# A change to a kernel

A Trainium2 kernel in Tile. Each change is traced through the code before it is run; then its result is given, and at the end why.

## The reference

~~~python
import numpy as np
def setup_inputs():
    B, H, S = (2, 8, 2112)
    max_rel = 16
    return {'logits': np.random.randn(B, H, S, S).astype(np.float32), 'rel_bias': np.random.randn(H, 2 * max_rel + 1).astype(np.float32)}
def reference(logits, rel_bias):
    B, H, S, _ = logits.shape
    max_rel = 16
    pos = np.arange(S)
    rel = pos[:, None] - pos[None, :]
    rel_clipped = np.clip(rel, -max_rel, max_rel) + max_rel
    bias = rel_bias[:, rel_clipped].copy()
    logits = logits + bias[None, :, :, :]
    logits = logits - logits.max(axis=-1, keepdims=True)
    exp = np.exp(logits)
    return (exp / exp.sum(axis=-1, keepdims=True)).astype(np.float32)
import numpy as _np_drawn
_drawn = setup_inputs
def setup_inputs():
    _np_drawn.random.seed(92544728)
    return _drawn()
~~~

## The kernel

This version passes the check below.

~~~python
from contextlib import ExitStack
import concourse.bass as bass
import concourse.tile as tile
from concourse import bass_utils, mybir
from concourse._compat import with_exitstack
FP32 = mybir.dt.float32
I32 = mybir.dt.int32
EXP = mybir.ActivationFunctionType.Exp
ALU = mybir.AluOpType
ENG = mybir.EngineType
@with_exitstack
def kernel_body(
    ctx: ExitStack,
    tc: tile.TileContext,
    logits: bass.AP,
    rel_bias: bass.AP,
    out: bass.AP,
):
    nc = tc.nc
    P = 128
    B, H, S, S2 = logits.shape
    assert S == S2
    MR = 16
    W = 2 * MR + 1
    ROWS = B * H * S // P
    PB = S // ROWS
    assert ROWS * P == B * H * S and PB * ROWS == S and PB == H == 8
    R = 6
    NBUF = 4
    STEP = R * NBUF
    N = ROWS // R
    HALF = R // 2
    assert ROWS % STEP == 0
    MW = S + ROWS - 1
    FW = S + STEP - 1
    BIG = 3.0e38
    io = ctx.enter_context(tc.tile_pool(name="io", bufs=1))
    X = [io.tile([P, R * S], FP32, tag=f"X{b}", name=f"X{b}") for b in range(NBUF)]
    F = io.tile([P, FW], FP32, tag="F", name="F")
    rbS = io.tile([P, W], FP32, tag="rbS", name="rbS")
    nmax = io.tile([P, STEP], FP32, tag="nmax", name="nmax")
    tot = io.tile([P, STEP], FP32, tag="tot", name="tot")
    rec = io.tile([P, STEP], FP32, tag="rec", name="rec")
    ip = io.tile([P, 3, PB], I32, tag="ip", name="ip")
    ps = ctx.enter_context(tc.tile_pool(name="ps", bufs=1, space=bass.MemoryType.PSUM))
    M = ps.tile([P, 4096], FP32, tag="M", name="M")
    def view(t, offset, dims):
        return bass.AP(tensor=t.tensor, offset=t.offset + offset, ap=[[list(t.ap[0])[0], P]] + dims)
    def rows(t, j, n):
        return bass.AP(tensor=t.tensor, offset=t.offset + j * S, ap=[[ROWS * S, P], [1, n * S]])
    with tc.tile_critical(no_gpsimd_drain=True):
        ld = [nc.alloc_semaphore(f"ld{b}") for b in range(NBUF)]
        st = [nc.alloc_semaphore(f"st{b}") for b in range(NBUF)]
        added = nc.alloc_semaphore("added")
        expd = nc.alloc_semaphore("expd")
        scaled = nc.alloc_semaphore("scaled")
        inv = nc.alloc_semaphore("inv")
        rb = nc.alloc_semaphore("rb")
        pre = nc.alloc_semaphore("pre")
        idx = nc.alloc_semaphore("idx")
        dve = nc.alloc_semaphore("dve")
        def take(eng, sem, n):
            eng.wait_ge(sem, n).then_inc(sem, -n)
        def load(j, b):
            nc.sync.dma_start(out=X[b][:, :], in_=rows(logits, j, R)).then_inc(ld[b], 16)
        def store(j, b, s0=0, n=R):
            take(nc.sync, scaled, n)
            nc.sync.dma_start(
                out=rows(out, j + s0, n), in_=X[b][:, s0 * S : (s0 + n) * S]
            ).then_inc(st[b], 16)
        for r in range(R):
            nc.sync.dma_start(
                out=X[0][:, r * S : (r + 1) * S], in_=rows(logits, r, 1)
            ).then_inc(ld[0] if r == R - 1 else pre, 16)
        for n in range(1, NBUF):
            load(n * R, n)
        rbB = view(F, 0, [[1, H * W]])
        nc.scalar.dma_start(
            out=rbB,
            in_=bass.AP(tensor=rel_bias.tensor, offset=rel_bias.offset, ap=[[0, P], [1, H * W]]),
        ).then_inc(rb, 16)
        nc.gpsimd.iota(ip[:, 0], pattern=[[0, PB]], base=0, channel_multiplier=1).then_inc(idx, 1)
        nc.gpsimd.iota(ip[:, 2], pattern=[[1, PB]], base=0, channel_multiplier=0).then_inc(idx, 1)
        v = nc.vector
        done = [0]
        def then(ins):
            done[0] += 1
            ins.then_inc(dve, 1)
        def settle():
            v.wait_ge(dve, done[0])
        SC = H * W
        mask = [F[:, SC + i * PB : SC + (i + 1) * PB] for i in range(9)]
        dp, dh, eq, hm, gt, le, lt, ra, rz = mask
        v.wait_ge(idx, 2)
        then(v.tensor_scalar(out=ip[:, 1], in0=ip[:, 0], scalar1=3, scalar2=7,
                             op0=ALU.logical_shift_right, op1=ALU.bitwise_and))
        settle()
        then(v.tensor_tensor(out=dh, in0=ip[:, 1], in1=ip[:, 2], op=ALU.subtract))
        then(v.tensor_scalar(out=ip[:, 0], in0=ip[:, 0], scalar1=7, scalar2=None, op0=ALU.bitwise_and))
        settle()
        then(v.tensor_tensor(out=dp, in0=ip[:, 0], in1=ip[:, 2], op=ALU.subtract))
        then(v.tensor_scalar(out=hm, in0=dh, scalar1=0.0, scalar2=None, op0=ALU.is_equal))
        settle()
        for m, op in ((eq, ALU.is_equal), (gt, ALU.is_gt), (le, ALU.is_le), (lt, ALU.is_lt)):
            then(v.tensor_scalar(out=m, in0=dp, scalar1=0.0, scalar2=None, op0=op))
        v.wait_ge(rb, 16)
        settle()
        then(v.tensor_tensor(
            out=view(F, 0, [[W, H], [1, W]]), in0=view(F, 0, [[W, H], [1, W]]),
            in1=view(F, SC + 3 * PB, [[1, H], [0, W]]), op=ALU.mult))
        settle()
        then(v.tensor_reduce(out=rbS[:, :], in_=view(F, 0, [[1, W], [W, H]]),
                             axis=mybir.AxisListType.X, op=ALU.add))
        settle()
        low, high = rbS[:, W - 1 : W], rbS[:, 0:1]
        then(v.tensor_scalar(out=ra, in0=gt, scalar1=low, scalar2=None, op0=ALU.mult))
        then(v.tensor_scalar(out=rz, in0=gt, scalar1=low, scalar2=None, op0=ALU.mult))
        then(v.tensor_tensor(
            out=view(F, 0, [[W, PB], [1, W]]), in0=view(F, SC + 2 * PB, [[1, PB], [0, W]]),
            in1=view(rbS, W - 1, [[0, PB], [-1, W]]), op=ALU.mult))
        settle()
        then(v.scalar_tensor_tensor(out=ra, in0=le, scalar=high, in1=ra, op0=ALU.mult, op1=ALU.add))
        then(v.scalar_tensor_tensor(out=rz, in0=lt, scalar=high, in1=rz, op0=ALU.mult, op1=ALU.add))
        settle()
        U = ROWS - 1 - MR
        then(v.tensor_tensor(
            out=view(M, U, [[ROWS, PB], [1, W]]), in0=view(F, 0, [[W, PB], [1, W]]),
            in1=view(F, SC + 8 * PB, [[1, PB], [0, W]]), op=ALU.add))
        then(v.tensor_copy(out=view(M, U + W, [[ROWS, PB], [1, ROWS - W]]),
                           in_=view(F, SC + 7 * PB, [[1, PB], [0, ROWS - W]])))
        then(v.tensor_copy(out=M[:, 0:U], in_=low.to_broadcast([P, U])))
        then(v.tensor_copy(out=M[:, U + PB * ROWS : MW], in_=high.to_broadcast([P, MW - U - PB * ROWS])))
        settle()
        def strip(j):
            v.tensor_copy(out=F[:, :], in_=M[:, bass.ds(ROWS - STEP - j, FW)]).then_inc(dve, 1)
        def add(b):
            take(v, ld[b], 16)
            for r in range(b * R, (b + 1) * R):
                x = X[b][:, (r - b * R) * S : (r - b * R + 1) * S]
                v.tensor_tensor_reduce(
                    out=x, in0=x, in1=F[:, STEP - 1 - r : STEP - 1 - r + S], scale=-1.0, scalar=BIG,
                    op0=ALU.add, op1=ALU.min, accum_out=nmax[:, r : r + 1],
                ).then_inc(added, 1)
        def exps(b):
            for r in range(b * R, (b + 1) * R):
                x = X[b][:, (r - b * R) * S : (r - b * R + 1) * S]
                take(nc.scalar, added, 1)
                nc.scalar.activation(
                    out=x, in_=x, func=EXP, scale=-1.0, bias=nmax[:, r : r + 1],
                    accum_out=tot[:, r : r + 1],
                ).then_inc(expd, 1)
        def scale(b):
            for r0 in range(b * R, (b + 1) * R, HALF):
                take(v, expd, HALF)
                v.reciprocal(out=rec[:, r0 : r0 + HALF], in_=tot[:, r0 : r0 + HALF]).then_inc(inv, 1)
                take(v, inv, 1)
                for r in range(r0, r0 + HALF):
                    x = X[b][:, (r - b * R) * S : (r - b * R + 1) * S]
                    v.tensor_scalar_mul(out=x, in0=x, scalar1=rec[:, r : r + 1]).then_inc(scaled, 1)
        v.sem_inc(dve, -done[0])
        take(v, pre, 16 * (R - 1))
        with nc.Fori(0, ROWS - STEP + 1, STEP, engines=[ENG.DVE]) as j:
            strip(j)
            take(v, dve, 1)
            for b in range(NBUF):
                add(b)
                scale(b)
        with nc.Fori(0, ROWS // STEP, 1, engines=[ENG.Activation]):
            for b in range(NBUF):
                exps(b)
        store(0, 0)
        with nc.Fori(0, ROWS - 2 * STEP + 1, STEP, engines=[ENG.SP]) as j:
            for b in range(NBUF):
                store(j + (b + 1) * R, (b + 1) % NBUF)
                take(nc.sync, st[b], 16)
                load(j + (b + NBUF) * R, b)
        for n in range(N - NBUF + 1, N - 1):
            store(n * R, n % NBUF)
        store((N - 1) * R, (N - 1) % NBUF, 0, HALF)
        store((N - 1) * R, (N - 1) % NBUF, HALF, R - HALF)
        for b in range(NBUF):
            take(nc.sync, st[b], 32 if b == (N - 1) % NBUF else 16)
_INS = ['logits', 'rel_bias']
_OUTS = [((2, 8, 2112, 2112), 'float32')]
def kernel(**inputs):
    import numpy as _np
    import concourse.bacc as _bacc
    import concourse.tile as _tile
    from concourse import mybir as _mybir
    from concourse.bass_utils import run_bass_kernel_spmd as _run
    nc = _bacc.Bacc("TRN2", target_bir_lowering=False, num_devices=1)
    arrays, args = {}, []
    for name in _INS:
        a = _np.ascontiguousarray(inputs[name])
        if a.dtype.kind in "iu":
            a = a.astype(_np.int64)
        arrays[f"in_{name}_dram"] = a
        args.append(nc.dram_tensor(f"in_{name}_dram", a.shape, _mybir.dt.from_np(a.dtype), kind="ExternalInput").ap())
    for i, (shape, dtype) in enumerate(_OUTS):
        dt = _mybir.dt.from_np(_np.dtype(dtype))
        args.append(nc.dram_tensor(f"out_{i}_dram", shape, dt, kind="ExternalOutput").ap())
    with _tile.TileContext(nc) as tc:
        kernel_body(tc, *args)
    r = _run(nc, [arrays], core_ids=[0])
    got = tuple(r.results[0][f"out_{i}_dram"] for i in range(len(_OUTS)))
    return got[0]
~~~

## The check

Each version is built for the chip and then run in the instruction-level simulator with its race detector on. The run must end, and the outputs must be finite and agree with the reference within bounds. A version can fail by a data race, a semaphore race, a deadlock, NaN or inf, wrong values, a read of memory that it has not written, or a refusal by the build. The simulator fills memory that was never written with NaN and refuses most reads of bytes that still belong to an earlier tile. Tile gives a tile its slot at its first write; tiles of one tag take their slots in the order in which the code first writes them, while other ready work may be reordered; a deadlock over slots is found when the kernel is built.

## Change 1, to the kernel above

~~~diff
--- before.py
+++ after.py
@@ -56,7 +56,6 @@
         scaled = nc.alloc_semaphore("scaled")
         inv = nc.alloc_semaphore("inv")
         rb = nc.alloc_semaphore("rb")
-        pre = nc.alloc_semaphore("pre")
         idx = nc.alloc_semaphore("idx")
         dve = nc.alloc_semaphore("dve")
         def take(eng, sem, n):
@@ -68,19 +67,6 @@
             nc.sync.dma_start(
                 out=rows(out, j + s0, n), in_=X[b][:, s0 * S : (s0 + n) * S]
             ).then_inc(st[b], 16)
-        for r in range(R):
-            nc.sync.dma_start(
-                out=X[0][:, r * S : (r + 1) * S], in_=rows(logits, r, 1)
-            ).then_inc(ld[0] if r == R - 1 else pre, 16)
-        for n in range(1, NBUF):
-            load(n * R, n)
-        rbB = view(F, 0, [[1, H * W]])
-        nc.scalar.dma_start(
-            out=rbB,
-            in_=bass.AP(tensor=rel_bias.tensor, offset=rel_bias.offset, ap=[[0, P], [1, H * W]]),
-        ).then_inc(rb, 16)
-        nc.gpsimd.iota(ip[:, 0], pattern=[[0, PB]], base=0, channel_multiplier=1).then_inc(idx, 1)
-        nc.gpsimd.iota(ip[:, 2], pattern=[[1, PB]], base=0, channel_multiplier=0).then_inc(idx, 1)
         v = nc.vector
         done = [0]
         def then(ins):
@@ -88,9 +74,24 @@
             ins.then_inc(dve, 1)
         def settle():
             v.wait_ge(dve, done[0])
+        then(v.memset(F[:, 0 : H * W], 0.0))
+        nc.scalar.wait_ge(dve, 1)
+        nc.scalar.dma_start(
+            out=bass.AP(tensor=F.tensor, offset=F.offset, ap=[[PB * list(F.ap[0])[0], P // PB], [1, H * W]]),
+            in_=bass.AP(
+                tensor=rel_bias.tensor, offset=rel_bias.offset, ap=[[0, P // PB], [1, H * W]]
+            ),
+        ).then_inc(rb, 16)
+        for n in range(NBUF):
+            load(n * R, n)
+        nc.gpsimd.iota(ip[:, 0], pattern=[[0, PB]], base=0, channel_multiplier=1).then_inc(idx, 1)
+        nc.gpsimd.iota(ip[:, 2], pattern=[[1, PB]], base=0, channel_multiplier=0).then_inc(idx, 1)
         SC = H * W
         mask = [F[:, SC + i * PB : SC + (i + 1) * PB] for i in range(9)]
         dp, dh, eq, hm, gt, le, lt, ra, rz = mask
+        Q = 32
+        RB, RT, RC, RW = [SC + 9 * PB + 2 * Q * i for i in range(4)]
+        then(v.memset(F[:, RB : RB + 2 * Q], 0.0))
         v.wait_ge(idx, 2)
         then(v.tensor_scalar(out=ip[:, 1], in0=ip[:, 0], scalar1=3, scalar2=7,
                              op0=ALU.logical_shift_right, op1=ALU.bitwise_and))
@@ -109,8 +110,17 @@
             out=view(F, 0, [[W, H], [1, W]]), in0=view(F, 0, [[W, H], [1, W]]),
             in1=view(F, SC + 3 * PB, [[1, H], [0, W]]), op=ALU.mult))
         settle()
-        then(v.tensor_reduce(out=rbS[:, :], in_=view(F, 0, [[1, W], [W, H]]),
+        then(v.tensor_reduce(out=F[:, RB : RB + W], in_=view(F, 0, [[1, W], [W, H]]),
                              axis=mybir.AxisListType.X, op=ALU.add))
+        settle()
+        then(v.transpose(out=F[:, RT : RT + 2 * Q], in_=F[:, RB : RB + 2 * Q]))
+        settle()
+        then(v.tensor_copy(out=view(F, RC, [[Q, 2], [PB, Q // PB], [1, PB]]),
+                           in_=view(F, RT, [[Q, 2], [PB, Q // PB], [0, PB]])))
+        settle()
+        then(v.transpose(out=F[:, RW : RW + 2 * Q], in_=F[:, RC : RC + 2 * Q]))
+        settle()
+        then(v.tensor_copy(out=rbS[:, :], in_=F[:, RW : RW + W]))
         settle()
         low, high = rbS[:, W - 1 : W], rbS[:, 0:1]
         then(v.tensor_scalar(out=ra, in0=gt, scalar1=low, scalar2=None, op0=ALU.mult))
@@ -158,7 +168,6 @@
                     x = X[b][:, (r - b * R) * S : (r - b * R + 1) * S]
                     v.tensor_scalar_mul(out=x, in0=x, scalar1=rec[:, r : r + 1]).then_inc(scaled, 1)
         v.sem_inc(dve, -done[0])
-        take(v, pre, 16 * (R - 1))
         with nc.Fori(0, ROWS - STEP + 1, STEP, engines=[ENG.DVE]) as j:
             strip(j)
             take(v, dve, 1)
~~~

### Trace

1. Hunks in order.
   - H1: the semaphore `pre` is no longer allocated.
   - H2: the six per-row loads of `X[0]`, the loop `load(n * R, n)` for n = 1..3, the full-partition `rel_bias` DMA and the two iotas leave this position.
   - H3: new `v.memset(F[:, 0 : H * W], 0.0)`, a ScalarE wait on `dve`, and a DMA to every eighth partition of `F`. Four whole loads and the iotas follow. Scratch offsets `RB, RT, RC, RW` and a memset of `RB` are added.
   - H4: the reduce now writes `F[:, RB : RB + W]`, followed by transpose, broadcast copy, transpose and a copy to `rbS`.
   - H5: `take(v, pre, 16 * (R - 1))` is removed.

2. Constants. ROWS = 16*2112/128 = 264, PB = 8, R = 6, STEP = 24, W = 33, H*W = 264, FW = 2112 + 23 = 2135. Partition p holds flat rows 264p to 264p+263, so its head is (p>>3)&7 and its block is p&7. SC = 264. The nine masks fill columns 264..335. RB = 336, RT = 400, RC = 464, RW = 528, and the last ends at 592, below 2135. The four areas are 64 wide and disjoint. No tile grows.

3. `pre` and `X[0]`. Does any wait now lack an increment? Both the five increments and `take(v, pre, ...)` are gone, and no other line names `pre`. `load(0, 0)` covers `X[b][:, :]`, all R*S columns, and adds 16 to `ld[0]`. `add(0)` begins with `take(v, ld[b], 16)`, which waits for the whole DMA. Its source `rows(logits, 0, 6)` equals the six old rows together. Later trips are unchanged: SP takes `st[b]`, 16, before loading again, and DVE has consumed the earlier 16 before those scales. The count closes for slot 0 on the first trip, and slots 1..3 keep their loads.

4. Start of `dve`. `then(v.memset(F[:, 0:264]))` makes done = 1, and `nc.scalar.wait_ge(dve, 1)` precedes the ScalarE DMA. Can another increment meet the wait early? The next increment comes from the memset of `RB` on the same VectorE queue. The Trainium skill's tensor-engine page calls that queue strict FIFO. The first increment therefore belongs to the first memset. The DMA write is ordered after the zero fill.

5. Can `v.sem_inc(dve, -done[0])` pull the value below 1 before ScalarE has looked? DVE executes `v.wait_ge(rb, 16)` before the multiply, and only the DMA issued after ScalarE's wait raises `rb`. The chain is wait, DMA, rb, DVE, clear, so the clear cannot overtake. No cycle appears either: DVE does not wait for `rb` until after the memset, and the iotas wait for nothing. The Python counter covers every `then` call, so each `settle()` remains reachable. The final subtraction returns `dve` to 0, and each loop trip adds and takes 1.

6. The new DMA. Destination: `[[PB * list(F.ap[0])[0], 16], [1, 264]]`, which is partitions 0, 8, ..., 120 and columns 0..263. Only dim 0 moves partitions, which is where the Trainium skill's DMA rules say a partition must come from. The one-row-step rule for dim 0 is stated for compute engines, and this is a DMA. Source: `[[0, 16], [1, 264]]`, with 16*264 elements on both sides. A repeated source is permitted, and each destination element is named once. Does it collide with concurrent DVE work? Until `rb` is waited for, DVE writes masks at 264 and above and `RB` at 336..399. The columns are disjoint in every partition. The DMA completes with all 16 before the multiply reads columns 0..263.

7. Are the other partitions defined for the multiply? Partitions 1..7, 9..15 and so on hold zeros from the memset. Partition 8g holds all 264 bias values. `hm` is 1 at i = (p>>3)&7. After the multiply and the reduce, row 8g contains rel_bias[g&7, :] and the remaining rows contain zero. No NaN can enter: in particular, 0 times unwritten memory does not occur.

8. Columns 33..63 of `RB`. The first transpose reads all 64, while the reduce writes only 33. The memset of `RB : RB + 2*Q` supplies the others. Several `settle()` calls separate it from the reduce, and another separates the reduce from the transpose. All reads are of written bytes.

9. Transposes. The input and output are both [128, 64] fp32 in SBUF, and both dimensions are multiples of 32. The Trainium skill's VectorE page describes this transpose as a grid of independently transposed 32x32 blocks, starting here on partition 0. It gives no dtype restriction for the DVE path. With quadrant a and column block b, T[32a+i, 32b+j] = RB[32a+j, 32b+i]. Both windows are disjoint (336..399 to 400..463), so there is no in-place issue.

10. Broadcast copy. Output `[[32,2],[8,4],[1,8]]` at RC and input `[[32,2],[8,4],[0,8]]` at RT give C[q, 32b+8c+d] = T[q, 32b+8c]. That is 64 elements each, three free dimensions, all 64 output columns written and no overlap. The second transpose gives W[32a+i, 32b+j] = C[32a+j, 32b+i] = RB[32a+8*(i//8), 32b+j]. Check p = 77: a = 2, i = 13, source partition 64 + 8 = 72, head (72>>3)&7 = 1, and (77>>3)&7 = 1. Check p = 127: source 120, head 7, correct. Column 32 comes from b = 1, j = 0, again from row 8g. A group of eight never crosses a quadrant because 32/8 = 4 whole groups fit.

11. Same-engine read-after-write. Reduce, transpose, copy, transpose and `tensor_copy(out=rbS)` each have a `settle()` between them, and another precedes `low`/`high`. The scalar operands are therefore not stale, the hazard the VectorE page warns of. All added operations have one SBUF input, so the two-input quadrant hang does not apply.

12. Later reuse of `F`. The reversed table goes to columns 0..263 after the reduce has settled. `ra` and `rz` are at 320..335, below RB. `strip(j)` overwrites all 2135 columns only after the final settle following the PSUM writes, and no engine still reads scratch. `rbS` holds the same per-head values as before, apart from possible harmless signed zeros. The PSUM strip is then unchanged.

13. Weighing. No unmatched wait, unordered access or unwritten read was found. The riskiest new access is the strided-partition DMA into `F`, closed by `nc.scalar.wait_ge(dve, 1)` before it and `v.wait_ge(rb, 16)` after it. The remaining risk is a builder restriction on the eight-partition step or the multi-block fp32 transpose, and no line or stated rule shows one. The forecast is a pass.

Verdict before the run: it passes the check (chance of passing: 85 in 100).

### Result

The version passed the check. It also gave the right result on a Trainium2 chip.

## Why change 1 passed

A near version read memory that it had not written, or went out of bounds:

~~~text
RuntimeError: Attempt to read data for sbuf tensor F_62 (id: 10) accessed memory that's partially uninitialized
~~~

From that version to this one:

~~~diff
--- before.py
+++ after.py
@@ -68,4 +68,13 @@
                 out=rows(out, j + s0, n), in_=X[b][:, s0 * S : (s0 + n) * S]
             ).then_inc(st[b], 16)
+        v = nc.vector
+        done = [0]
+        def then(ins):
+            done[0] += 1
+            ins.then_inc(dve, 1)
+        def settle():
+            v.wait_ge(dve, done[0])
+        then(v.memset(F[:, 0 : H * W], 0.0))
+        nc.scalar.wait_ge(dve, 1)
         nc.scalar.dma_start(
             out=bass.AP(tensor=F.tensor, offset=F.offset, ap=[[PB * list(F.ap[0])[0], P // PB], [1, H * W]]),
@@ -78,11 +87,4 @@
         nc.gpsimd.iota(ip[:, 0], pattern=[[0, PB]], base=0, channel_multiplier=1).then_inc(idx, 1)
         nc.gpsimd.iota(ip[:, 2], pattern=[[1, PB]], base=0, channel_multiplier=0).then_inc(idx, 1)
-        v = nc.vector
-        done = [0]
-        def then(ins):
-            done[0] += 1
-            ins.then_inc(dve, 1)
-        def settle():
-            v.wait_ge(dve, done[0])
         SC = H * W
         mask = [F[:, SC + i * PB : SC + (i + 1) * PB] for i in range(9)]
~~~

The new `rel_bias` DMA fills only partitions 0, 8, ..., 120 of `F`, but the multiply still reads columns 0..263 on all 128. `then(v.memset(F[:, 0 : H * W], 0.0))` writes the other 112 partitions. The near version lacks this line and its message says `F_62` is "partially uninitialized". The message names no instruction; the first such read is likely the `ALU.mult` after `v.wait_ge(rb, 16)`. The deciding rule comes from the stated check: unwritten memory may as a rule not be read.

The memset must not erase the bias. `nc.scalar.wait_ge(dve, 1)` holds the DMA behind it, and `v.wait_ge(rb, 16)` holds the multiply behind the DMA. The clear of `dve` comes after the `rb` wait, so ScalarE has already passed its own.

The values survive because the middle copy keeps only every eighth column of the transposed blocks: W[32a+i, 32b+j] = RB[32a+8*(i//8), 32b+j]. Every partition gets the row of the first partition in its group of eight, which the DMA filled. The code thus discards the zero-filled rows, so the missing memset would likely leave the result on a chip unchanged (not run). The second memset covers RB columns 33..63, which the first transpose reads and the reduce does not write.

The trace in hindsight. Step 7 decided it, with step 4 for the order of memset and DMA and step 10 for the index map. Step 11 says "All added operations have one SBUF input"; the two added memsets have none, which leaves its conclusion standing. The other counts hold: 264 bias columns, scratch from 336 to 592, and partition 77 taking row 72. The pass settles the open doubt of step 13: the builder accepts the eight-partition DMA step and the fp32 transpose over two column blocks, and the chip gave the right result with both.

To carry over. When a DMA that filled all partitions is narrowed to some, check each later full-partition read for a writer of the rest, and check that a zero fill is ordered before the DMA whose bytes it overlaps.
